# A change to a kernel

A Trainium2 kernel in Tile for eight cores. Each change is traced through the code before it is run; then its result is given, and at the end why.

## The inputs

From the reference program:

~~~python
D_MODEL = 1024
BATCH = 1
SEQ = 512
DEPTH = 2
CHUNK = 64
RMS_EPS = 1e-6
S5_WIDTH = 512
S5_GROUP_CH = 16
S5_GROUPS = S5_WIDTH // S5_GROUP_CH
S5_STATE = 64
ML_HEADS = 4
ML_HEAD_DIM = 128
ML_WIDTH = ML_HEADS * ML_HEAD_DIM
ML_CONV = 4
AB_IN = S5_WIDTH + 3 * ML_WIDTH
AB_OUT = S5_WIDTH + ML_WIDTH
SWA_Q_HEADS = 16
SWA_KV_HEADS = 2
SWA_GROUP = SWA_Q_HEADS // SWA_KV_HEADS
SWA_HEAD_DIM = 64
SWA_WINDOW = 128
SWA_WIN_CHUNKS = SWA_WINDOW // CHUNK
SWA_QKV = (SWA_Q_HEADS + 2 * SWA_KV_HEADS) * SWA_HEAD_DIM
N_REL_BUCKETS = 32
REL_MAX_DIST = 128
D_FF = 2816
FFN_CONV = 3
N_EVEN = (DEPTH + 1) // 2
N_ODD = DEPTH // 2
kernel_name = 'hybrid_s5_mlstm_swa_convffn'
~~~

The reference program's inputs, by name, type and shape, before any split over the cores:

~~~text
x: bfloat16 [1, 512, 1024]
rel_bias: bfloat16 [32, 16]
norm_mix_g: bfloat16 [2, 1024]
norm_ffn_g: bfloat16 [2, 1024]
norm_final_g: bfloat16 [1024]
ffn_w_up: bfloat16 [2, 1024, 5632]
ffn_conv_w: bfloat16 [2, 3, 2816]
ffn_conv_b: bfloat16 [2, 2816]
ffn_w_down: bfloat16 [2, 2816, 1024]
ab_w_in: bfloat16 [1, 1024, 2048]
s5_log_dt: bfloat16 [1, 32]
s5_a_re: bfloat16 [1, 32, 64]
s5_a_im: bfloat16 [1, 32, 64]
s5_b_re: bfloat16 [1, 32, 64, 16]
s5_b_im: bfloat16 [1, 32, 64, 16]
s5_c_re: bfloat16 [1, 32, 16, 64]
s5_c_im: bfloat16 [1, 32, 16, 64]
s5_d: bfloat16 [1, 512]
s5_w_glu: bfloat16 [1, 512, 512]
ml_conv_w: bfloat16 [1, 4, 512]
ml_conv_b: bfloat16 [1, 512]
ml_w_q: bfloat16 [1, 4, 128, 128]
ml_w_k: bfloat16 [1, 4, 128, 128]
ml_w_gates: bfloat16 [1, 1536, 8]
ml_b_gates: bfloat16 [1, 8]
ml_norm_g: bfloat16 [1, 512]
ab_w_out: bfloat16 [1, 1024, 1024]
swa_w_qkv: bfloat16 [1, 1024, 1280]
swa_b_qkv: bfloat16 [1, 1280]
swa_sinks: bfloat16 [1, 16]
swa_w_o: bfloat16 [1, 1024, 1024]
~~~

## The kernel

This version passes the check below. Parts that the changes do not touch are left out, as marked.

~~~python
import math
import ml_dtypes
import numpy as np
import concourse.bass as bass
from concourse import mybir
BF = mybir.dt.bfloat16
HF = mybir.dt.float16
F32 = mybir.dt.float32
I32 = mybir.dt.int32
ACT = mybir.ActivationFunctionType
OP = mybir.AluOpType
AX = mybir.AxisListType
ALL = ("core_a", "core_b", "hbm")
HEAD = ("core_a", "core_b")
def _tap(tc, name, ap):
    pass
def input_shard_spec():
    return {
        "ffn_conv_w": (None, None, ALL),
        "ffn_conv_b": (None, ALL),
        "ffn_w_down": (None, ALL, None),
        "s5_log_dt": (None, ALL),
# ... lines 23 to 40 left out
NTAU = 9
NREV = 8
NJ = 65
NN = NTAU + NREV + NJ
def _bucket(rel):
    nb, max_exact = 16, 8
    n = np.abs(rel)
    scaled = np.log(np.maximum(n, 1) / max_exact) / np.log(128 / max_exact) * (nb - max_exact)
    large = np.minimum(max_exact + scaled.astype(np.int32), nb - 1)
    return (rel > 0).astype(np.int32) * nb + np.where(n < max_exact, n, large)
# ... lines 51 to 74 left out
def kernel(tc, ins, outs):
    nc = tc.nc
    out = outs[0]
    V, A, T, G, SP = nc.vector, nc.scalar, nc.tensor, nc.gpsimd, nc.sync
# ... lines 79 to 85 left out
    with (
# ... lines 87 to 89 left out
        tc.tile_pool(name="dr", bufs=1, space=bass.MemoryType.DRAM) as DR,
    ):
        def psum():
            return PS.tile([128, 512], F32, name="ps", tag="ps")
        def psumb(dt=BF):
            return PS.tile([128, 1024], dt, name="psb", tag="ps")
        def tmpf():
            return WK.tile([128, 256], F32, name="tf", tag="tf", bufs=8)
        def tmpb(dt=HF):
            return WK.tile([128, 256], dt, name="tb16", tag="tb16", bufs=8)
        def prep(shape):
            return WK.tile(shape, F32, name="prep", tag="prep", bufs=6)
        def mm(o, l, r, start, stop):
            T.matmul(o, l, r, start=start, stop=stop)
        xo = W.tile([64, 1024], BF, name="xo")
        xv = ins["x"][0].rearrange("(h t) d -> h t d", h=2)
        SP.dma_start(out=xo[:], in_=xv[:, bass.ds(pid * 32, 32), :])
        cst = W.tile([128, 384], BF, name="cst")
        A.dma_start(out=cst[:], in_=c_dram[:, :])
        rows = W.tile([40, 128], BF, name="rows")
        A.dma_start(out=rows[0:16, :], in_=ins["norm_mix_g"][:, :].rearrange("l (d p) -> (l d) p", p=128))
        cf32 = W.tile([128, NN + 2], F32, name="cf32")
        A.dma_start(out=cf32[:], in_=f_dram[:, :])
        warm = W.tile([128, 1], F32, name="warm")
        V.memset(warm[:], 0.0)
        A.activation(warm[:], warm[:], ACT.Exp)
        def rep2(ap):
            return bass.AP(ap.tensor, ap.offset, [[64, 4], [0, 2], [1, 64]])
        r2 = W.tile([8, 128], BF, name="r2")
        G.dma_start(out=r2[0:4, :].rearrange("g (e s) -> g e s", e=2), in_=rep2(ins["s5_a_re"][0]))
        G.dma_start(out=r2[4:8, :].rearrange("g (e s) -> g e s", e=2), in_=rep2(ins["s5_a_im"][0]))
        ldt = W.tile([128, 4], BF, name="ldt")
        G.dma_start(out=ldt[:], in_=ins["s5_log_dt"][0:1, :].broadcast_to([128, 4]))
        bA = W.tile([128, 4, 16], BF, name="bA")
        bre = ins["s5_b_re"][0].rearrange("g p c -> p g c")
        bim = ins["s5_b_im"][0].rearrange("g p c -> p g c")
        G.dma_start(out=bA[0:64], in_=bre)
        G.dma_start(out=bA[64:128], in_=bim)
        WIN = W.tile([128, 8, 384], BF, name="WIN")
# ... lines 129 to 132 left out
        rows2 = W.tile([7, 128], BF, name="rows2")
# ... lines 134 to 144 left out
        bg = W.tile([8, 1], BF, name="bg")
        SP.dma_start(out=bg[:, :], in_=ins["ml_b_gates"][0].unsqueeze(1))
        sel = W.tile([16, 274], F32, name="sel")
        SP.dma_start(out=sel[:], in_=s_dram[:, :])
        cA = W.tile([64, 128], BF, name="cA")
        SP.dma_start(out=cA[:, 0:64], in_=ins["s5_c_re"][0].rearrange("g c p -> (g c) p"))
        SP.dma_start(out=cA[:, 64:128], in_=ins["s5_c_im"][0].rearrange("g c p -> (g c) p"))
        WQ = W.tile([128, 128], BF, name="WQ")
        WKk = W.tile([128, 128], BF, name="WKk")
        SP.dma_start(out=WQ[:], in_=ins["ml_w_q"][0, 0])
        SP.dma_start(out=WKk[:], in_=ins["ml_w_k"][0, 0])
        wg8 = W.tile([128, 3, 8], BF, name="wg8")
# ... lines 157 to 160 left out
        WGLU = W.tile([64, 8, 64], BF, name="WGLU")
        SP.dma_start(out=WGLU[:], in_=ins["s5_w_glu"][0].rearrange("(r p) c -> p r c", p=64))
        WOUT = W.tile([128, 1024], BF, name="WOUT")
# ... lines 164 to 166 left out
        fcr = W.tile([11, 352], BF, name="fcr")
        V.memset(fcr[:], 0.0)
        WUP = [W.tile([128, 8, 704], BF, name=f"wu{l}") for l in range(2)]
        WDN = [W.tile([128, 3, 1024], BF, name=f"wd{l}") for l in range(2)]
        WQKV = W.tile([128, 8, 320], BF, name="WQKV")
        WO = W.tile([128, 1024], BF, name="WO")
        hot = W.tile([32, 192], F32, name="hot")
        rb = W.tile([32, 2], BF, name="rb")
        snk = W.tile([128, 1], BF, name="snk")
        kvh = pid // 4
        def load_up(l):
            src = ins["ffn_w_up"][l].rearrange("(d p) c -> p d c", p=128)
            for d0 in range(0, 8, 4):
                SP.dma_start(out=WUP[l][:, d0:d0 + 4, 0:352], in_=src[:, d0:d0 + 4, bass.ds(pid * 352, 352)])
                SP.dma_start(out=WUP[l][:, d0:d0 + 4, 352:704], in_=src[:, d0:d0 + 4, bass.ds(pid * 352 + 2816, 352)])
        def load_dn(l):
            SP.dma_start(out=WDN[l][:, 0:2, :], in_=ins["ffn_w_down"][l, 0:256, :].rearrange("(m p) d -> p m d", p=128))
            SP.dma_start(out=WDN[l][0:96, 2, :], in_=ins["ffn_w_down"][l, 256:352, :])
        def load_rows3():
            SP.dma_start(out=fcr[0:6, :], in_=ins["ffn_conv_w"].rearrange("l j c -> (l j) c"))
            SP.dma_start(out=fcr[6:8, :], in_=ins["ffn_conv_b"][:, :])
            bq = ins["swa_b_qkv"]
            SP.dma_start(out=fcr[8:9, 0:128], in_=bq[:, bass.ds(pid * 128, 128)])
            for e in range(2):
                SP.dma_start(out=fcr[9:10, 64 * e:64 * e + 64], in_=bq[:, bass.ds(kvh * 64 + 1024, 64)])
            SP.dma_start(out=fcr[10:11, 0:64], in_=bq[:, bass.ds(kvh * 64 + 1152, 64)])
        def load_attn():
            src = ins["swa_w_qkv"][0].rearrange("(d p) c -> p d c", p=128)
            SP.dma_start(out=WQKV[:, :, 0:128], in_=src[:, :, bass.ds(pid * 128, 128)])
            SP.dma_start(out=WQKV[:, :, 128:192], in_=src[:, :, bass.ds(kvh * 64 + 1024, 64)])
            SP.dma_start(out=WQKV[:, :, 192:256], in_=src[:, :, bass.ds(kvh * 64 + 1024, 64)])
            SP.dma_start(out=WQKV[:, :, 256:320], in_=src[:, :, bass.ds(kvh * 64 + 1152, 64)])
            SP.dma_start(out=WO[:], in_=ins["swa_w_o"][0])
        def gate(dst, dep):
            V.tensor_copy(dst, dep)
        NX = 4
        xnb = [[W.tile([128, 8, 8, 32], HF, name=f"XN{i}{h}") for h in range(2)] for i in range(2)]
        pob = [[W.tile([128, 8, 8, 32], HF, name=f"PO{i}{h}") for h in range(2)] for i in range(1)]
        qib = [[W.tile([128, 8, 256], HF, name=f"QI{i}{h}") for h in range(2)] for i in range(2)]
        XN = [xnb[i % 2] for i in range(NX)]
        PO = [pob[0] for i in range(NX)]
        QI = [qib[i % 2] for i in range(NX)]
        GS = [W.tile([16, 256], F32, name=f"GS{h}") for h in range(2)]
        GR = [W.tile([16, 256], F32, name=f"GR{h}") for h in range(2)]
        G2 = [W.tile([64, 256], HF, name=f"G2{h}") for h in range(2)]
        GA = [qib[1][h][0:64] for h in range(2)]
        FS = [W.tile([128, 256], BF, name=f"FS{h}") for h in range(2)]
        FR = [xnb[0][h][:].rearrange("p r d t -> p r (d t)").bitcast(BF) for h in range(2)]
        idb = cst[:, 0:128]
        idh = W.tile([128, 128], HF, name="idh")
# ... lines 217 to 219 left out
        eyef = W.tile([128, 128], F32, name="eyef")
# ... lines 221 to 223 left out
        trif = W.tile([128, 128], F32, name="trif")
        G.tensor_copy(trif[:], trib)
        ones = W.tile([128, 128], BF, name="ones")
        V.memset(ones[:], 1.0)
        onesD = W.tile([128, 128], BF, name="onesD")
        V.memset(onesD[:], 1.0 / 1024)
        onesH = W.tile([128, 128], BF, name="onesH")
        V.memset(onesH[:], 1.0 / 128)
        onef = W.tile([128, 256], F32, name="onef")
        G.memset(onef[:], 1.0)
        XMB = W.tile([128, 515], HF, name="XMB")
        G.memset(XMB[:, 0:3], 0.0)
        U2 = [W.tile([128, 288], BF, name=f"U2{h}") for h in range(2)]
        for h in range(2):
            G.memset(U2[h][0:64, 0:32], 0.0)
        Wt = W.tile([128, 4, 8, 64], BF, name="Wt")
        V.memset(Wt[:], 0.0)
        Bpad = W.tile([128, 4, 192], BF, name="Bpad")
        V.memset(Bpad[:], 0.0)
        Z = W.tile([128, 4, 65], F32, name="Z")
        V.memset(Z[:, :, 0:1], 0.0)
        wrm = W.tile([128, 512], BF, name="wrm")
        V.memset(wrm[:], 0.0)
        def fill(n):
            p = psum()
            for i in range(n):
                mm(p[:], ones[:], wrm[:], i == 0, i == n - 1)
        hT = [W.tile([128, 8, 32], F32, name=f"hT{h}") for h in range(2)]
# ... lines 252 to 257 left out
        PRG = W.tile([128, 40], F32, name="PRG")
        PRF = W.tile([128, 3, 11], F32, name="PRF")
        V.memset(PRF[:, 2], 0.0)
        GROUPS = [list(range(8))]
# ... lines 262 to 264 left out
        with tc.collective(replica_groups=GROUPS, shared_outs=shared, sems=n_sems) as cc:
            free = list(cc.sems)
            def exchange(dst, src, dsta, **kw):
                s = free.pop(0)
                inc = cc.remote_dma_broadcast_einops(dst, src, remote_sem=s, **kw)
                cc.wait_inc(s, inc, acquire=[dsta])
            def weave(*gs):
                gs = list(gs)
                while gs:
                    for g in list(gs):
                        try:
                            next(g)
                        except StopIteration:
                            gs.remove(g)
            def b_sum(i, h):
                p = st["bp", h] = psum()
                for r in range(8):
                    mm(p[:, 0:256], idh[:], QI[i][h][:, r, :], r == 0, r == 7)
            def b_acc(h, gcol, dt=F32):
                hv = hT[h][:].rearrange("p d t -> p (d t)")
                V.tensor_tensor(hv, st["bp", h][:, 0:256], hv, op=OP.add)
                sq = st["nsq", h] = WK.tile([128, 8, 32], BF, name="sq")
                A.activation(sq[:], hT[h][:], ACT.Square)
                hg = st["nhg", h] = (tmpf() if dt == F32 else tmpb(dt))[:].rearrange("p (d t) -> p d t", d=8)
                V.tensor_tensor(hg, hT[h][:], PRG[:, gcol:gcol + 8].unsqueeze(2).broadcast_to([128, 8, 32]), op=OP.mult)
            def b_add(i, h, gcol, dt=F32):
                b_sum(i, h)
                b_acc(h, gcol, dt)
            def b_mean(h):
                p = st["nm", h] = psum()
                for d in range(8):
                    mm(p[:, 0:32], onesD[:], st["nsq", h][:, d, :], d == 0, d == 7)
            def b_chain(h):
                rs = st["nrs", h] = WK.tile([128, 1, 32], F32, name="rs")
                y, src = rs[:, 0, :], st["nm", h][:, 0:32]
                xh = WK.tile([128, 32], F32, name="nx32")
                u = WK.tile([128, 32], F32, name="nu32")
                V.tensor_scalar(xh[:], src, 1e-6, 0.5, op0=OP.add, op1=OP.mult)
                yield
                V.tensor_scalar(y.bitcast(I32), xh[:].bitcast(I32), -0.5, float(0x5F3759DF - (1 << 22)), op0=OP.mult, op1=OP.add)
                yield
                for _ in range(2):
                    V.tensor_tensor(u[:], y, y, op=OP.mult)
                    yield
                    V.tensor_tensor(u[:], u[:], xh[:], op=OP.mult)
                    yield
                    V.scalar_tensor_tensor(y, u[:], 1.5, y, op0=OP.subtract, op1=OP.mult)
                    yield
            def b_norm(h):
                b_mean(h)
                weave(b_chain(h))
            def b_scale(h, dst):
                V.tensor_tensor(dst, st["nhg", h], st["nrs", h][:].broadcast_to([128, 8, 32]), op=OP.mult)
            def b_send(i, h):
                xs = tmpb()
                b_scale(h, xs[:].rearrange("p (d t) -> p d t", d=8))
                exchange(XN[i][h][:].rearrange("p r d t -> p r (d t)"), xs[:],
                         XN[i][h][:], repeat="R p f -> S p R f")
# ... lines 323 to 339 left out
            def xpart(i, h):
                po = PO[i][h]
                exchange(QI[i][h][:], po[:].rearrange("p s d t -> p s (d t)"), QI[i][h][:], rearrange="R p S f -> S p R f")
            EN = mybir.EngineType
            MAN = {EN.PE, EN.Activation, EN.DVE, EN.Pool}
# ... lines 345 to 350 left out
            for h in range(2):
                sq_.append(WK.tile([128, 8, 32], BF, name="sq"))
# ... lines 353 to 358 left out
            for h in range(2):
# ... lines 360 to 362 left out
                xh_.append(WK.tile([128, 32], F32, name="nx32"))
                u_.append(WK.tile([128, 32], F32, name="nu32"))
                rs_.append(WK.tile([128, 1, 32], F32, name="rs"))
                xs_.append(tmpb())
            nl = cf32[:, 0:NN]
            NP = NTAU + NREV
            MAGIC = 12582912.0
            are = W.tile([128, 4], F32, name="are")
            V.tensor_scalar(are[:], pr2[:, 0:4], -1e-4, None, op0=OP.min)
            aim = W.tile([128, 4], F32, name="aim")
            V.tensor_copy(aim[:], pr2[:, 4:8])
            dtt = W.tile([128, 4], F32, name="dtt")
            A.activation(dtt[:], ldt[:], ACT.Exp)
            rd = W.tile([128, 4, 1], F32, name="rd")
            V.tensor_tensor(rd[:, :, 0], are[:], dtt[:], op=OP.mult)
            th = W.tile([128, 4, 1], F32, name="th")
            V.scalar_tensor_tensor(th[:, :, 0], aim[:], 1.0 / (2 * math.pi), dtt[:], op0=OP.mult, op1=OP.mult)
            mag = W.tile([128, 4, NP], F32, name="mag")
# ... lines 381 to 393 left out
            for h in range(2):
                V.tensor_tensor(xs_[h][:].rearrange("p (d t) -> p d t", d=8), hg_[h], rs_[h][:].broadcast_to([128, 8, 32]), op=OP.mult)
                exchange(XN[0][h][:].rearrange("p r d t -> p r (d t)"), xs_[h][:], XN[0][h][:], repeat="R p f -> S p R f")
            fill(9)
            def bc16(t):
                return t[:].unsqueeze(2).broadcast_to([128, 4, 16])
            def b4(t, n):
                return t[:].unsqueeze(2).broadcast_to([128, 4, n, 16])
            def m4(t, lo, n):
                return t[:, :, lo:lo + n].unsqueeze(3).broadcast_to([128, 4, n, 16])
            def sc1(lo, n, E):
                tn, kk = prep([128, 2, 4, n]), prep([128, 2, 4, n])
                V.tensor_tensor(tn[:, 0], th[:].broadcast_to([128, 4, n]), nl[:, lo:lo + n].unsqueeze(1).broadcast_to([128, 4, n]), op=OP.mult)
                if E is A:
                    A.activation(tn[:, 1], tn[:, 0], ACT.Copy, bias=0.25)
                    A.activation(kk[:], tn[:], ACT.Copy, bias=MAGIC)
                else:
                    V.tensor_scalar(tn[:, 1], tn[:, 0], 0.25, None, op0=OP.add)
                    V.tensor_scalar(kk[:], tn[:], MAGIC, None, op0=OP.add)
                return tn, kk
            def sc2(t, n, name):
                tn, kk = t
                f = "p a g n -> p (a g n)"
                V.scalar_tensor_tensor(tn[:].rearrange(f), kk[:].rearrange(f), MAGIC, tn[:].rearrange(f), op0=OP.subtract, op1=OP.subtract)
                o = W.tile([128, 2, 4, n], F32, name=name)
                A.activation(o[:], tn[:], ACT.Sin, scale=-2 * 3.1415925)
                return o[:, 0], o[:, 1]
# ... lines 421 to 423 left out
            bgf = W.tile([8, 1], F32, name="bgf")
# ... lines 425 to 430 left out
            PR2 = W.tile([128, 7], F32, name="PR2")
            V.tensor_copy(PR2[:], p[:, 0:7])
            hp2 = W.tile([128, 7], F32, name="hp2")
            V.tensor_scalar(hp2[:], PR2[:], 0.5, None, op0=OP.mult)
            p25 = W.tile([128, 1], F32, name="p25")
            V.tensor_scalar(p25[:], PR2[:, 6:7], 0.25, None, op0=OP.mult)
            DML = W.tile([128, 4, 128], HF, name="DML")
# ... lines 438 to 440 left out
            t1 = W.tile([128, 4], F32, name="t1")
            t2 = W.tile([128, 4], F32, name="t2")
            rden = W.tile([128, 4], F32, name="rden")
# ... lines 444 to 448 left out
            KT = W.tile([128, 512], HF, name="KT")
            QT = W.tile([128, 512], HF, name="QT")
            VN = W.tile([128, 4, 128], HF, name="VN")
            OG = W.tile([128, 512], HF, name="OG")
            YY = W.tile([128, 512], HF, name="YY")
            Mb = W.tile([128, 512], F32, name="Mb")
            acol = W.tile([128, 4], F32, name="acol")
            st = {}
            def xk(i, h, d):
                return XN[i][h][:, :, d, :]
            def proj(h, lo):
                p = psum()
                for d in range(8):
                    mm(p[:, 0:256].rearrange("p (r t) -> p r t", r=8), WIN[:, d, lo:lo + 128], xk(0, h, d), d == 0, d == 7)
                return p
            def s1x(h):
                px = proj(h, 128)
                A.copy(XMB[:, 3 + 256 * h:259 + 256 * h], px[:, 0:256])
            def s1u(h):
                hs = 256 * h
                pu = st["pu", h] = proj(h, 0)
            def s1w(h):
                hs = 256 * h
                pu = st["pu", h]
                pus = pu[0:64, 0:256].rearrange("p (j s) -> p s j", s=8)
                A.activation(OG[64:128, hs:hs + 256], pu[64:128, 0:256], ACT.Tanh, scale=0.5)
                V.tensor_copy(U2[h][0:64, 32:288].rearrange("p (s j) -> p s j", s=8), pus)
                A.copy(U2[h][64:128, 0:256].rearrange("p (s j) -> p s j", s=8), pus)
                V.tensor_scalar(OG[64:128, hs:hs + 256], OG[64:128, hs:hs + 256], 1.0, hp2[64:128, 5:6], op0=OP.add, op1=OP.mult)
            def s1v(h):
                pv = proj(h, 256)
                st["vT", h] = tmpb()
                A.copy(st["vT", h][:], pv[:, 0:256])
            def s1c(h):
                hs = 256 * h
                pc = psum()
                for j in range(4):
                    mm(pc[:, 0:256], DML[:, j, :], XMB[:, hs + j:hs + j + 256], j == 0, j == 3)
                tz = tmpf()
                A.activation(tz[:], pc[:, 0:256], ACT.Tanh, bias=hp2[:, 4:5], scale=0.5)
                zz = tmpf()
                V.tensor_scalar(zz[:], pc[:, 0:256], PR2[:, 4:5], None, op0=OP.add)
                xc = st["xc", h] = tmpb()
                V.scalar_tensor_tensor(xc[:], tz[:], 1.0, zz[:], op0=OP.add, op1=OP.mult)
            def s1q(h):
                hs = 256 * h
                xc = st["xc", h]
                pq = psum()
                mm(pq[:, 0:256], WQ[:], xc[:], True, True)
                mm(pq[:, 256:512], WKk[:], xc[:], True, True)
                A.activation(QT[:, hs:hs + 256], pq[:, 0:256], ACT.Copy, scale=0.5)
                V.tensor_scalar(KT[:, hs:hs + 256], pq[:, 256:512], 0.5, None, op0=OP.mult)
            def s1g(h):
                hs = 256 * h
                vT = st["vT", h]
                pg = psum()
                mm(pg[0:16, 0:256], wg16[:, 2].rearrange("p s a -> p (s a)"), vT[:], True, False)
                mm(pg[0:16, 0:256], wg16[:, 0].rearrange("p s a -> p (s a)"), QT[:, hs:hs + 256], False, False)
                mm(pg[0:16, 0:256], wg16[:, 1].rearrange("p s a -> p (s a)"), KT[:, hs:hs + 256], False, True)
                V.tensor_scalar(GS[h][:], pg[0:16, 0:256], bg4[:], None, op0=OP.add)
                exchange(GR[h][:], GS[h][:], GR[h][:], rearrange="R (S a) t -> S (R a) t")
            def s1n(h):
                vT = st["vT", h]
                pt = psumb(HF)
                for e in range(2):
                    T.transpose(pt[:, e * 128:(e + 1) * 128], vT[:, e * 128:(e + 1) * 128], idh[:])
                A.copy(VN[:, 2 * h:2 * h + 2, :], pt[:, 0:256].rearrange("p (e v) -> p e v", e=2))
            sbB = W.tile([128, 4, 16], F32, name="sbB")
            V.tensor_scalar(sbB[0:64], bA[64:128], sgn[0:64], None, op0=OP.mult)
            V.tensor_scalar(sbB[64:128], bA[0:64], sgn[64:128], None, op0=OP.mult)
            mc = W.tile([128, 4, NP], F32, name="mc")
            V.tensor_tensor(mc[:], mag[:], cosP, op=OP.mult)
            ms = W.tile([128, 4, NP], F32, name="ms")
            V.tensor_tensor(ms[:], mag[:], sinP, op=OP.mult)
            nr = W.tile([128, 4], F32, name="nr")
            V.tensor_scalar(nr[:], mc[:, :, 1], -1.0, None, op0=OP.add)
            qr = W.tile([128, 4], F32, name="qr")
            qi = W.tile([128, 4], F32, name="qi")
            t3 = W.tile([128, 4], F32, name="t3")
            t4 = W.tile([128, 4], F32, name="t4")
# ... lines 529 to 548 left out
            bg4 = W.tile([16, 1], F32, name="bg4")
# ... lines 550 to 554 left out
            wg16 = W.tile([128, 3, 8, 2], BF, name="wg16")
# ... lines 556 to 560 left out
            Cc = W.tile([128, 4, 16], F32, name="Cc")
            Cs = W.tile([128, 4, 16], F32, name="Cs")
            nsg = W.tile([128, 1], F32, name="nsg")
# ... lines 564 to 567 left out
            Bc = W.tile([128, 4, 16], F32, name="Bc")
            Bs = W.tile([128, 4, 16], F32, name="Bs")
            tb = W.tile([128, 4, 16], F32, name="tb")
            tc2 = W.tile([128, 4, 16], F32, name="tc2")
# ... lines 572 to 577 left out
            RR = W.tile([128, 4, 9, 16], BF, name="RR")
            RM = W.tile([128, 4, 9, 16], BF, name="RM")
# ... lines 580 to 615 left out
            SL = W.tile([128, 4, 4, 128], BF, name="SL")
            SM = W.tile([128, 4, 4, 128], BF, name="SM")
# ... lines 618 to 628 left out
            r8 = W.tile([128, 4, 32], F32, name="r8")
            V.tensor_copy(r8[:], mag[:, :, 8:9].broadcast_to([128, 4, 32]))
            def s2a(h):
                ps = st["ps", h] = psum()
                for w_, base in ((SL, 0), (SM, 128)):
                    for g in range(4):
                        for i in range(4):
                            mm(ps[:, base + g * 32:base + g * 32 + 32], w_[:, g, i, :], U2[h][:, (2 * i + 1) * 32:(2 * i + 2) * 32], i == 0, i == 3)
            def s2z(h):
# ... lines 638 to 649 left out
                zc = st["zc", h] = WK.tile([128, 4, 32], BF, name="zc")
                zs = st["zs", h] = WK.tile([128, 4, 32], BF, name="zs")
# ... lines 652 to 655 left out
            def s2b(h):
                zc, zs = st["zc", h], st["zs", h]
                py = st["py", h] = psum()
                for n, tau in enumerate((1, 3, 5, 7)):
                    mm(py[0:64, (tau - 1) * 32:256], KP[:, n, :], U2[h][:, 0:(9 - tau) * 32], n == 0, False)
                pi = psum()
                for g in range(4):
                    o = pi[0:32, g * 128:(g + 1) * 128].rearrange("p (t c) -> p t c", t=8)
                    mm(o, zc[:, g, :], RR[:, g, 1:9, :], True, False)
                    mm(o, zs[:, g, :], RM[:, g, 1:9, :], False, True)
                YI = st["YI", h] = WK.tile([32, 8, 4, 16], BF, name="YI")
                A.copy(YI[:].rearrange("p t g c -> p g t c"), pi[0:32, :].rearrange("p (g t c) -> p g t c", g=4, t=8))
            def s2c(h):
                py, YI = st["py", h], st["YI", h]
                for t in range(8):
                    mm(py[0:64, t * 32:(t + 1) * 32], YI[:, t].rearrange("p g c -> p (g c)"), idb[0:32, 0:32], False, t == 7)
                sq = st["gsq", h] = tmpf()[0:64, :]
                A.activation(sq, py[0:64, 0:256], ACT.Square, scale=4.0)
            def s2g(h):
                sq, py = st["gsq", h], st["py", h]
                y = py[0:64, 0:256]
                V.tensor_scalar(sq, sq, 0.044715, 1.0, op0=OP.mult, op1=OP.add)
                V.tensor_tensor(sq, sq, y, op=OP.mult)
                A.activation(sq, sq, ACT.Tanh, scale=4 * math.sqrt(2 / math.pi))
            def s2h(h):
                sq, py = st["gsq", h], st["py", h]
                y = py[0:64, 0:256]
                V.scalar_tensor_tensor(G2[h][:], sq, 1.0, y, op0=OP.add, op1=OP.mult)
                exchange(GA[h], G2[h][:], GA[h], repeat="R p f -> S p R f")
            Fc = W.tile([128, 4], F32, name="Fc")
            em = W.tile([128, 4], F32, name="em")
            ab = W.tile([128, 4], F32, name="gab")
            ig = W.tile([128, 4], F32, name="gig")
            ls = W.tile([128, 4], F32, name="gls")
            pl = W.tile([128, 3], F32, name="gpl")
            def s3a():
                pg = psum()
                for t in range(4):
                    mm(pg[:, 2 * t:2 * t + 2], GR[t // 2][:, (t % 2) * 128:(t % 2) * 128 + 128], sel[:, 272:274], True, True)
                pgv = pg[:, 0:8].rearrange("p (t a) -> p t a", a=2)
                A.activation(ab[:], pgv[:, :, 1], ACT.Abs)
                A.activation(ab[:], ab[:], ACT.Exp, scale=-1.0)
                A.activation(ab[:], ab[:], ACT.Ln, bias=1.0)
                V.tensor_copy(ig[:], pgv[:, :, 0])
                V.scalar_tensor_tensor(ls[:], pgv[:, :, 1], 0.0, ab[:], op0=OP.min, op1=OP.subtract)
                V.tensor_tensor_scan(pl[:], onef[:, 0:3], ls[:, 0:3], 0.0, op0=OP.mult, op1=OP.add)
            def s3b():
                pF = psum()
                mm(pF[:, 0:4], trif[:], ls[:], True, False)
                mm(pF[:, 1:4], onef[:, 0:128], pl[:], False, True)
                V.tensor_tensor(acol[:], ig[:], pF[:, 0:4], op=OP.subtract)
                V.tensor_copy(Fc[:], pF[:, 0:4])
            def s3p():
                pab = psum()
                for t in range(4):
                    mm(pab[:, t * 128:(t + 1) * 128], acol[:, t:t + 1].broadcast_to([128, 128]), eyef[:], True, True)
                for h in range(2):
                    hs = 256 * h
                    V.tensor_tensor_scan(Mb[:, hs:hs + 256], onef[:], pab[:, hs:hs + 256], 0.0 if h == 0 else Mb[:, 255:256], op0=OP.mult, op1=OP.max)
            def s3m():
                pe = psum()
                for t in range(4):
                    mm(pe[:, t:t + 1], Mb[0:1, t * 128:(t + 1) * 128], onef[0:1, 0:1], True, True)
                V.tensor_tensor(em[:], pe[:, 0:4], Fc[:], op=OP.add)
                A.activation(em[:], em[:], ACT.Exp, scale=-2.0)
            def s3d(h):
                hs = 256 * h
                for t in range(2 * h + 2):
                    c0 = 128 if t == 2 * h + 1 else 0
                    D = tmpf()
                    V.tensor_scalar(D[:, c0:256], Mb[:, hs + c0:hs + 256], acol[:, t:t + 1], 0.0, op0=OP.subtract, op1=OP.max)
                    Db = st["D", h, t] = WK.tile([128, 256], HF, name="Db", tag="Db", bufs=6)
                    A.activation(Db[:, c0:256], D[:, c0:256], ACT.Exp, scale=-1.0)
                    yield
                for t in range(2 * h, 2 * h + 2):
                    c0 = 128 * (t - 2 * h)
                    Db = st["D", h, t]
                    V.tensor_tensor(Db[:, c0:c0 + 128], Db[:, c0:c0 + 128], trib, op=OP.mult)
                    yield
            def s3s(h):
                hs = 256 * h
                for t in range(2 * h + 2):
                    c0 = 128 if t == 2 * h + 1 else 0
                    pS = st["pS", h, t] = psum()
                    mm(pS[:, c0:256], KT[:, t * 128:(t + 1) * 128], QT[:, hs + c0:hs + 256], True, True)
            def s3w(h, lo=0, hi=None):
                for t in range(lo, 2 * h + 2 if hi is None else hi):
                    c0 = 128 if t == 2 * h + 1 else 0
                    Wm = st["Wm", h, t] = WK.tile([128, 256], HF, name="Wm", tag="Wm", bufs=6)
                    V.scalar_tensor_tensor(Wm[:, c0:256], st["pS", h, t][:, c0:256], 128 ** -0.5, st["D", h, t][:, c0:256], op0=OP.mult, op1=OP.mult)
            def s3t(h):
                pn, pd = st["pn", h], st["pd", h] = psum(), psum()
                nt = 2 * h + 2
                for t in range(nt):
                    c0 = 128 if t == 2 * h + 1 else 0
                    Wm = st["Wm", h, t]
                    mm(pn[:, c0:256], VN[:, t, :], Wm[:, c0:256], t == 0, t == nt - 1)
                    for e in range(c0 // 128, 2):
                        mm(pd[:, e:e + 1], Wm[:, e * 128:(e + 1) * 128], ones[:, 0:1], t == 0 and e == 0, t == nt - 1)
            def s3k(h):
                pn, pd = st["pn", h], st["pd", h]
                sq = tmpb(BF)
                A.activation(sq[:], pn[:, 0:256], ACT.Square)
                pm = st["pm", h] = psum()
                for e in range(2):
                    mm(pm[:, e:e + 1], sq[:, e * 128:(e + 1) * 128], onesH[:, 0:1], True, True)
                dd = st["dd", h] = WK.tile([128, 2], F32, name="dd")
                A.activation(dd[:], pd[:, 0:2], ACT.Square)
            def s3n(h):
                dd, pm = st["dd", h], st["pm", h]
                y = st["cf", h] = WK.tile([128, 2], F32, name="cf")
                u = WK.tile([128, 2], F32, name="nu2")
                V.tensor_tensor(dd[:], dd[:], em[:, 2 * h:2 * h + 2], op=OP.max)
                yield
                V.scalar_tensor_tensor(dd[:], dd[:], 1e-6, pm[:, 0:2], op0=OP.mult, op1=OP.add)
                yield
                V.tensor_scalar(dd[:], dd[:], 1e-36, 1e36, op0=OP.max, op1=OP.min)
                yield
                V.tensor_scalar(y[:].bitcast(I32), dd[:].bitcast(I32), -0.5, float(0x5F3759DF), op0=OP.mult, op1=OP.add)
                yield
                V.tensor_scalar(dd[:], dd[:], 0.5, None, op0=OP.mult)
                for _ in range(2):
                    V.tensor_tensor(u[:], y[:], y[:], op=OP.mult)
                    yield
                    V.tensor_tensor(u[:], u[:], dd[:], op=OP.mult)
                    yield
                    V.scalar_tensor_tensor(y[:], u[:], 1.5, y[:], op0=OP.subtract, op1=OP.mult)
                    yield
            def s3f(h):
                hs = 256 * h
                pn, cf = st["pn", h], st["cf", h]
                hi = slice(64, 128)
                pc = psum()
                for e in range(2):
                    mm(pc[hi, e * 128:(e + 1) * 128], cf[:, e:e + 1].broadcast_to([128, 64]), eyef[:], True, True)
                og = tmpf()
                V.tensor_tensor(og[hi], pc[hi, 0:256], OG[hi, hs:hs + 256], op=OP.mult)
                V.tensor_tensor(YY[hi, hs:hs + 256], pn[hi, 0:256], og[hi], op=OP.mult)
            def s4a(h):
                s4a_p(h)
                s4a_v(h)
            def s4a_p(h):
                pz = psum()
                for r in range(8):
                    mm(pz[0:64, 0:256], WGLU[:, r, :], GA[h][:, r, :], r == 0, r == 7)
                tg = st["tg"] = tmpf()[0:64]
                A.activation(tg, pz[0:64, 0:256], ACT.Tanh)
            def s4a_v(h):
                hs, tg = 256 * h, st["tg"]
                V.scalar_tensor_tensor(YY[0:64, hs:hs + 256].rearrange("p (j s) -> p s j", s=8),
                                       tg.rearrange("p (s j) -> p s j", s=8), 1.0,
                                       G2[h][:].rearrange("p (s j) -> p s j", s=8), op0=OP.add, op1=OP.mult)
            def s4b(h):
                hs = 256 * h
                send_partials(0, h, lambda k, d: WOUT[:, d * 128:(d + 1) * 128], lambda k: YY[:, hs:hs + 256], 1, (0, 2), h == 1)
            s3a()
            A.preload_act_table_set("exp_and_others")
            s2a(0)
            s3b()
            p = psum()
            pk = p[:, 0:256].rearrange("p (t g c) -> p t g c", t=4, g=4)
            for g in range(4):
                mm(pk[:, :, g, :], Bpad[:, g, 64:192], RR[:, g, 1:8:2, :], True, False)
                mm(pk[:, :, g, :], Bpad[:, g, 0:128], RR[:, g, 0:8:2, :], False, True)
            KP = W.tile([128, 4, 64], BF, name="KP")
            A.copy(KP[0:64], p[0:64, 0:256].rearrange("p (t c) -> p t c", t=4))
            A.copy(KP[64:128, 1:4, :], p[64:128, 64:256].rearrange("p (t c) -> p t c", t=3))
            weave(s2z(0))
            V.scalar_tensor_tensor(KP[64:128, 0, :], idb[64:128, 64:128], p25[64:128], p[64:128, 0:64], op0=OP.mult, op1=OP.add)
            s3p()
            s2a(1)
            s2b(0)
            s3s(0)
            fill(2)
            d0 = s3d(0)
            next(d0)
            next(d0)
            s2c(0)
            rbf = W.tile([32, 2], F32, name="rbf")
            V.tensor_copy(rbf[:], rb[:])
            snf = W.tile([128, 1], F32, name="snf")
            V.tensor_copy(snf[:], snk[:])
            p = psum()
            mm(p[0:2, 0:192], rbf[:], hot[:], True, True)
            fr = W.tile([2, 192], BF, name="fr")
            A.copy(fr[:], p[0:2, 0:192])
            fd = DR.tile([2, 192], BF, name="fd")
            SP.dma_start(out=fd[:], in_=fr[:])
            HK = W.tile([128, 128], BF, name="HK")
            for e in range(2):
                src = fd[e:e + 1, 0:128]
                hank = bass.AP(src.tensor, src.offset, [[1, 64], [1, 128]])
                SP.dma_start(out=HK[64 * e:64 * e + 64, :], in_=hank)
            AK = W.tile([128, 576], HF, name="AK")
            G.memset(AK[:, 0:64], 0.0)
            AQ = W.tile([128, 512], HF, name="AQ")
            AV = W.tile([128, 8, 64], HF, name="AV")
            AVT = W.tile([64, 576], HF, name="AVT")
            G.memset(AVT[:, 0:64], 0.0)
            p = psumb()
            T.transpose(p[:, 0:40], rows[:, :], idb[0:40, 0:40])
            V.tensor_copy(PRG[:, 16:40], p[:, 16:40])
            NBF = W.tile([128, 3, 8], F32, name="NBF")
            p = psumb()
            for m in range(3):
                n = 128 if m < 2 else 96
                T.transpose(p[0:n, m * 16:m * 16 + 11], fcr[:, m * 128:m * 128 + n], idb[0:11, 0:11])
            for m in range(3):
                n = 128 if m < 2 else 96
                V.tensor_copy(PRF[0:n, m], p[0:n, m * 16:m * 16 + 11])
                V.tensor_scalar(NBF[0:n, m], p[0:n, m * 16:m * 16 + 8], 0.5, None, op0=OP.mult)
            GB = [[W.tile([128, 514], HF, name=f"GB{m}") for m in range(3)]] * 2
            for m in range(3):
                G.memset(GB[0][m][:, 0:2], 0.0)
            DF = [W.tile([128, 3, 3, 128], HF, name=f"DF{l}") for l in range(2)]
            def build_df(l):
                G.tensor_tensor(DF[l][:], idh[:].unsqueeze(1).unsqueeze(1).broadcast_to([128, 3, 3, 128]),
                                PRF[:, :, 3 * l:3 * l + 3].unsqueeze(3).broadcast_to([128, 3, 3, 128]), op=OP.mult)
            s2g(0)
            weave(d0)
            s3w(0)
            s2h(0)
            build_df(0)
            s3m()
            fill(3)
            z1 = s2z(1)
            next(z1)
            s3t(0)
            fill(2)
            s3k(0)
            fill(1)
            next(z1)
            next(z1)
            weave(s3n(0), z1)
            d1 = s3d(1)
            s4a(0)
            s2b(1)
            next(d1)
            next(d1)
            s3f(0)
            s2c(1)
            s3s(1)
            s2g(1)
            s4b(0)
            next(d1)
            next(d1)
            s2h(1)
            s3w(1, 0, 2)
            weave(d1)
            s3w(1, 2, 4)
            fill(6)
            s3t(1)
            b_sum(0, 0)
            s3k(1)
            p = psum()
            mm(p[:, 0:128], flipb, HK[:], True, True)
            B1 = W.tile([128, 1, 128], F32, name="B1")
            A.copy(B1[:, 0, :], p[:, 0:128])
            B0 = W.tile([128, 128], F32, name="B0")
            G.tensor_copy(B0[:], B1[:, 0, :])
            G.memset(B0[:, 0:64], -1e30)
            b_acc(0, 16)
            s4a_p(1)
            b_mean(0)
            weave(s3n(1), b_chain(0))
            b_send(1, 0)
            s4a_v(1)
            s3f(1)
            s4b(1)
            xpart(0, 1)
            build_df(1)
            fill(1)
            KN = (128, 128, 96)
            def up(l, h, lo, n):
                p = psum()
                for d in range(8):
                    mm(p[0:n, 0:256].rearrange("p (r t) -> p r t", r=8), WUP[l][:, d, lo:lo + n], xk(1 + 2 * l, h, d), d == 0, d == 7)
                return p
            def fg(l, h, m):
                n, hs = KN[m], 256 * h
                p = up(l, h, m * 128, n)
                A.copy(GB[l][m][0:n, 2 + hs:258 + hs], p[0:n, 0:256])
            def fv(l, h, m):
                st["fv", m] = up(l, h, 352 + m * 128, KN[m])
            def fc(l, h, m):
                n, hs = KN[m], 256 * h
                p = psum()
                for j in range(3):
                    mm(p[0:n, 0:256], DF[l][0:n, m, j, 0:n], GB[l][m][0:n, hs + j:hs + j + 256], j == 0, j == 2)
                t = tmpb()
                A.activation(t[0:n], p[0:n, 0:256], ACT.Tanh, bias=NBF[0:n, m, 6 + l:7 + l], scale=0.5)
                z = tmpb()
                A.activation(z[0:n], p[0:n, 0:256], ACT.Identity, bias=PRF[0:n, m, 6 + l:7 + l])
                st["ft", m], st["fz", m] = t, z
            def fz(m):
                n = KN[m]
                g = st["fgz", m] = WK.tile([128, 256], HF, name=f"fz{m}")
                V.scalar_tensor_tensor(g[0:n], st["ft", m][0:n], 1.0, st["fz", m][0:n], op0=OP.add, op1=OP.mult)
            def fa(m):
                n = KN[m]
                a = st["fa", m] = WK.tile([128, 256], HF, name=f"fa{m}")
                V.scalar_tensor_tensor(a[0:n], st["fv", m][0:n, 0:256], 0.5, st["fgz", m][0:n], op0=OP.mult, op1=OP.mult)
            def fd_(l, h):
                send_partials(1 + 2 * l, h, lambda k, d: WDN[l][0:KN[k], k, d * 128:(d + 1) * 128], lambda k: st["fa", k][0:KN[k], :], 3)
            def nop(*a):
                pass
            def lift(f, *args):
                f(*args)
                yield
            def ffn(l, h, b0, b1, chain, b2, b3=nop):
                for m in range(3):
                    fg(l, h, m)
                b0()
                for m in range(3):
                    fc(l, h, m)
                fv(l, h, 0)
                b1()
                ch = chain()
                next(ch)
                next(ch)
                fz(0)
                next(ch)
                next(ch)
                fz(1)
                next(ch, None)
                next(ch, None)
                fv(l, h, 1)
                fa(0)
                fz(2)
                weave(ch)
                b2()
                fa(1)
                fv(l, h, 2)
                b3()
                fa(2)
                fd_(l, h)
            def aproj(h, lo, n):
                p = psum()
                for d in range(8):
                    mm(p[0:n, 0:256].rearrange("p (r t) -> p r t", r=8), WQKV[:, d, lo:lo + n], xk(2, h, d), d == 0, d == 7)
                return p
            def aq(h):
                p = aproj(h, 0, 128)
                A.activation(AQ[:, 256 * h:256 * h + 256], p[:, 0:256], ACT.Identity, bias=PRF[:, 0, 8:9])
            def ak(h):
                p = aproj(h, 128, 128)
                A.activation(AK[:, 64 + 256 * h:320 + 256 * h], p[:, 0:256], ACT.Identity, bias=PRF[:, 0, 9:10])
            def av(h):
                p = aproj(h, 256, 64)
                A.activation(AVT[:, 64 + 256 * h:320 + 256 * h], p[0:64, 0:256], ACT.Identity, bias=PRF[0:64, 0, 10:11])
            def asc(h):
                hs = 256 * h
                pS = psum()
                for c in range(4):
                    for e in range(2):
                        r = slice(64 * e, 64 * e + 64)
                        mm(pS[r, c * 128:(c + 1) * 128], AQ[r, hs + 64 * c:hs + 64 * c + 64], AK[r, hs + 64 * c:hs + 64 * c + 128], True, True)
                S = st["aS"] = WK.tile([128, 4, 128], F32, name="aS", tag="aS", bufs=1)
                pSv = pS[:].rearrange("p (c k) -> p c k", c=4)
                mx = st["amx"] = WK.tile([128, 4], F32, name="amx")
                if h == 0:
                    V.scalar_tensor_tensor(S[:, 0, :], pSv[:, 0, :], 0.125, B0[:], op0=OP.mult, op1=OP.add)
                    V.scalar_tensor_tensor(S[:, 1, :], pSv[:, 1, :], 0.125, B1[:, 0, :], op0=OP.mult, op1=OP.add)
                else:
                    V.scalar_tensor_tensor(S[:, 0:2], pSv[:, 0:2], 0.125, B1[:].broadcast_to([128, 2, 128]), op0=OP.mult, op1=OP.add)
                for x in range(2):
                    c = slice(2 * x, 2 * x + 2)
                    if x:
                        V.scalar_tensor_tensor(S[:, c], pSv[:, c], 0.125, B1[:].broadcast_to([128, 2, 128]), op0=OP.mult, op1=OP.add)
                    V.tensor_reduce(mx[:, c], S[:, c], axis=AX.X, op=OP.max)
                    V.tensor_scalar(mx[:, c], mx[:, c], snf[:], -1.0, op0=OP.max, op1=OP.mult)
            def aex(h, part):
                S, mx = st["aS"], st["amx"]
                if part == 0:
                    st["aden"] = WK.tile([128, 4], F32, name="aden")
                    st["aP"] = WK.tile([128, 4, 128], HF, name="aP")
                    st["aes"] = WK.tile([128, 4], F32, name="aes")
                else:
                    A.activation(st["aes"][:], mx[:], ACT.Exp, bias=snf[:])
                for c in ((0, 1) if part == 0 else (2, 3)):
                    A.activation(st["aP"][:, c, :], S[:, c, :], ACT.Exp, bias=mx[:, c:c + 1], accum_out=st["aden"][:, c:c + 1])
            def avt(h):
                hs = 256 * h
                pw = psumb(HF)
                for c in range(4):
                    T.transpose(pw[:, c * 64:(c + 1) * 64], AVT[:, hs + 64 * c:hs + 64 * c + 128], idh[0:64, 0:64])
                A.copy(AV[:, 4 * h:4 * h + 4, :], pw[:, 0:256].rearrange("p (c v) -> p c v", c=4))
            def adn(h):
                den, es, Pm = st["aden"], st["aes"], st["aP"]
                rdn = WK.tile([128, 4, 1], F32, name="ardn")
                for x in range(2):
                    c = slice(2 * x, 2 * x + 2)
                    V.tensor_tensor(den[:, c], den[:, c], es[:, c], op=OP.add)
                    yield
                    V.reciprocal(rdn[:, c, 0], den[:, c])
                    yield
                    V.tensor_tensor(Pm[:, c], Pm[:, c], rdn[:, c].broadcast_to([128, 2, 128]), op=OP.mult)
                    yield
            def atr(h):
                PT = st["aPT"] = WK.tile([128, 4, 128], HF, name="aPT")
                for x in range(2):
                    pT = psumb(HF)
                    for c in range(2):
                        T.transpose(pT[:, c * 128:(c + 1) * 128], st["aP"][:, 2 * x + c, :], idh[:])
                    V.tensor_copy(PT[:, 2 * x:2 * x + 2, :], pT[:, 0:256].rearrange("p (c q) -> p c q", c=2))
            def apv(h):
                po = psum()
                for c in range(4):
                    for e in range(2):
                        mm(po[64 * e:64 * e + 64, c * 64:(c + 1) * 64], AV[:, 4 * h + c, :], st["aPT"][:, c, 64 * e:64 * e + 64], True, True)
                oT = st["aoT", h] = tmpb()
                A.copy(oT[:], po[:, 0:256])
            def awo(h):
                send_partials(2, h, lambda k, d: WO[:, d * 128:(d + 1) * 128], lambda k: st["aoT", h][:], 1)
            def f_mean(h):
                p = st["nm", h] = psum()
                for q in range(4):
                    for d in range(8):
                        mm(p[32 * q:32 * q + 32, 0:1], st["nsq", h][:, d, :], onesD[:, 0:1], d == 0, d == 7)
            def f_tr(h):
                p = st["fp", h] = psumb(HF)
                for d in range(8):
                    q, e = d // 2, d % 2
                    T.transpose(p[32 * q:32 * q + 32, e * 128:(e + 1) * 128], st["nhg", h][:, d, :], idh[:])
            def f_chain(h):
                y = st["nrs", h] = WK.tile([128, 1], F32, name="fy")
                xh = WK.tile([128, 1], F32, name="fx")
                u = WK.tile([128, 1], F32, name="fu")
                V.tensor_scalar(xh[:], st["nm", h][:, 0:1], 1e-6, 0.5, op0=OP.add, op1=OP.mult)
                yield
                V.tensor_scalar(y[:].bitcast(I32), xh[:].bitcast(I32), -0.5, float(0x5F3759DF - (1 << 22)), op0=OP.mult, op1=OP.add)
                yield
                for _ in range(2):
                    V.tensor_scalar(u[:], y[:], y[:], xh[:], op0=OP.mult, op1=OP.mult)
                    yield
                    V.scalar_tensor_tensor(y[:], u[:], 1.5, y[:], op0=OP.subtract, op1=OP.mult)
                    yield
            def f_out(h):
                A.activation(FS[h][:], st["fp", h][:, 0:256], ACT.Copy, scale=st["nrs", h][:])
                exchange(FR[h], FS[h][:], FR[h], repeat="R p f -> S p R f")
                for q in range(4):
                    eng = SP if q % 2 == 0 else A
                    eng.dma_start(out=out[0, 256 * h:256 * h + 256, 256 * q:256 * q + 256].rearrange("(r t) f -> t r f", r=8),
                                  in_=FR[h][32 * q:32 * q + 32, :, :])
            def attn(h, i, o, gcol, xo_):
                aq(h)
                ak(h)
                av(h)
                asc(h)
                b_sum(i, o)
                aex(h, 0)
                b_acc(o, gcol)
                aex(h, 1)
                avt(h)
                fill(4)
                b_mean(o)
                fill(3)
                weave(b_chain(o), adn(h))
                fill(4)
                b_send(xo_, o)
                atr(h)
                apv(h)
                awo(h)
            ffn(0, 0, lambda: b_add(0, 1, 16), lambda: b_mean(1), lambda: b_chain(1), lambda: b_send(1, 1))
            ffn(0, 1, lambda: b_add(1, 0, 8), lambda: b_mean(0), lambda: b_chain(0), lambda: b_send(2, 0))
            attn(0, 1, 1, 8, 2)
            attn(1, 2, 0, 24, 3)
            ffn(1, 0, lambda: b_add(2, 1, 24), lambda: b_mean(1), lambda: b_chain(1), lambda: b_send(3, 1))
            ffn(1, 1, lambda: b_add(3, 0, 32, HF), lambda: f_mean(0), lambda: f_chain(0), nop, lambda: (f_tr(0), f_out(0)))
            fill(12)
            b_add(3, 1, 32, HF)
            f_mean(1)
            f_tr(1)
            weave(f_chain(1))
            f_out(1)
            man.__exit__(None, None, None)
~~~

## The check

Each version is built for the chip and then run in the instruction-level simulator with its race detector on. The run must end, and the outputs must be finite and agree with the reference within bounds. A version can fail by a data race, a semaphore race, a deadlock, NaN or inf, wrong values, a read of memory that it has not written, or a refusal by the build. The simulator fills memory that was never written with NaN and refuses most reads of bytes that still belong to an earlier tile. Tile gives a tile its slot at its first write; tiles of one tag take their slots in the order in which the code first writes them, while other ready work may be reordered; a deadlock over slots is found when the kernel is built.

## Change 1, to the kernel above

~~~diff
--- before.py
+++ after.py
@@ -917,10 +917,12 @@
             b_acc(0, 16)
             s4a_p(1)
             b_mean(0)
+            fill(8)
             weave(s3n(1), b_chain(0))
             b_send(1, 0)
             s4a_v(1)
             s3f(1)
+            fill(4)
             s4b(1)
             xpart(0, 1)
             build_df(1)
@@ -950,7 +952,7 @@
             def fz(m):
                 n = KN[m]
                 g = st["fgz", m] = WK.tile([128, 256], HF, name=f"fz{m}")
-                V.scalar_tensor_tensor(g[0:n], st["ft", m][0:n], 1.0, st["fz", m][0:n], op0=OP.add, op1=OP.mult)
+                G.scalar_tensor_tensor(g[0:n], st["ft", m][0:n], 1.0, st["fz", m][0:n], op0=OP.add, op1=OP.mult)
             def fa(m):
                 n = KN[m]
                 a = st["fa", m] = WK.tile([128, 256], HF, name=f"fa{m}")
@@ -968,26 +970,22 @@
                 b0()
                 for m in range(3):
                     fc(l, h, m)
+                    fz(m)
                 fv(l, h, 0)
                 b1()
                 ch = chain()
-                next(ch)
-                next(ch)
-                fz(0)
-                next(ch)
-                next(ch)
-                fz(1)
+                for _ in range(4):
+                    next(ch)
+                fa(0)
                 next(ch, None)
                 next(ch, None)
                 fv(l, h, 1)
-                fa(0)
-                fz(2)
+                fa(1)
                 weave(ch)
+                fv(l, h, 2)
+                fa(2)
                 b2()
-                fa(1)
-                fv(l, h, 2)
                 b3()
-                fa(2)
                 fd_(l, h)
             def aproj(h, lo, n):
                 p = psum()
~~~

### Trace

1. The diff, in order.
 a. `fill(8)` after `b_mean(0)`: one `ps` tile, eight PE matmuls of `ones` on `wrm`.
 b. `fill(4)` between `s3f(1)` and `s4b(1)`: one more `ps` tile, four matmuls.
 c. `fz`: the multiply moves from `V` to `G`. It reads `st["ft", m]` and `st["fz", m]` (tag `tb16`) and writes tag `fz{m}`.
 d. `ffn`: `fz(m)` joins the `fc` loop. The chain takes four bare steps in a row, then `fa(0)`; `fa(1)`, `fv(2)` and `fa(2)` move ahead of `b2()` and `b3()`; `fd_` stays last.

2. Hunk a, slots. `fill` takes `p = psum()` and runs `mm(p[:], ones[:], wrm[:], i == 0, i == n - 1)`. For n = 8, trip 0 has start, trips 1 to 6 neither flag, trip 7 stop. The output is 512 fp32, which is 2 KiB and exactly one bank. Both operands have memsets far earlier. Can the tile starve for a slot? `ps` tiles with later readers at that point are `pn` and `pd` of h=1 (read by `s3f`), `pm` (read by `s3n`) and `nm` of h=0 (read by `b_chain`): four. `bp` had its last reader in `b_acc(0, 16)`, `pz` in the Tanh of `s4a_p(1)`, and the flip product in `A.copy(B1...)`; all stand before the fill and none depends on it. The fill is the fifth tile. Earlier, `s3s(1)` writes four `pS` tiles while `py` of h=1 still awaits `s2h(1)`, so the pool already has to hold at least five. The bank is the fill's own while it is live, so its start flag, which the Trainium skill says clears bits across the whole 2 KiB bank, touches no open group.

3. Hunk b. After `s3f(1)` the readers of `pn` and `pc` are already issued on V, and `nm` was read in the chain. `fill(4)` has start on trip 0 and stop on trip 3. `s4b(1)` follows with new tiles of its own. `send_partials` is left out, but its place relative to its own inputs is unchanged. The fill consumes nothing that `s4b` produces, so no wait circle forms.

4. Hunk c, legality. Does GpSimd touch PSUM here? In `fc`, `t = tmpb()` and `z = tmpb()` come from `WK`, and `g` is `WK.tile([128, 256], HF, ...)`. The PSUM tile `p` is read only by the two `A.activation` calls. The PSUM operand `st["fv", m]` belongs to `fa`, still on V. So the skill's ban on GpSimd in PSUM is met. Shapes are [128, 256] for m = 0 and 1 and [96, 256] for m = 2, all from partition 0. Operands are fp16 with an immediate 1.0, add then mult. Whether the builder offers `scalar_tensor_tensor` on `G` is not shown by any printed line: `G` elsewhere has `tensor_tensor`, `tensor_copy` and `memset`. The Trainium skill does not forbid that operation on GpSimd. It does state that a two-input op is about twice as slow there, which is cost only. This stays the one legality doubt.

5. Hunk c, ordering. `fa(m)` reads `st["fgz", m]` on V, written by G: a RAW dependency across engines on a tile Tile tracks. `fz(m)` reads ACT's two outputs, also tracked. When a `tb16` slot is rewritten by a later `tmpb()`, the WAR is against a Pool read instead of a DVE read, and the release depends on all accessors. The skill warns that consecutive Pool instructions do not order the eight Q7 cores; here no `fz` reads what an earlier Pool instruction wrote on other partitions, for each is elementwise on its own partitions and its inputs come from ACT. In `fc`, `PRF` and `DF` are read by ACT and PE and unaffected.

6. Hunk d, definitions before reads. Trip m=0: `fc(0)` sets `st["ft", 0]` and `st["fz", 0]`, then `fz(0)` sets `st["fgz", 0]`. Trips 1 and 2 do the same. `fv(l, h, 0)` sets `st["fv", 0]`, and `fa(0)` comes after it; `fv(1)` precedes `fa(1)`; `fv(2)` precedes `fa(2)`. `fd_` reads `st["fa", k]` for k = 0..2, all set.

7. Hunk d, generators. `b_chain` yields 2 + 2×3 = 8 times: four bare `next`, two with default, and `weave` takes the last two and the end. `f_chain` yields 2 + 2×2 = 6 times: four bare, two more, and `weave` takes the end. No bare `next` meets StopIteration. In both, the final statement of the chain runs before `weave` returns, hence before `b2()`; `b_scale` and `f_out` therefore read a finished `nrs`.

8. Hunk d, tag counts. `tb16` has eight slots. In the last `ffn`, `b_add(3, 0, 32, HF)` takes one slot until `f_tr(0)` in `b3`, now after `fa(2)`. `fc` takes six more, each pair last read by its own `fz`. That is seven at most, and Pool now frees them earlier than before. `fz{m}` is read by `fa(m)` in the same call, so the next call's `fz(m)` waits only on an earlier `fa(m)`. PSUM: `nm`, `fv0`, then `fv1`, `fv2`, each consumed by the `fa` placed directly after it (with `fp` only afterwards); earlier code held no fewer.

9. Hunk d, exchanges. Does the later `b_send` change what remote writes overwrite? The order of `exchange` calls is still `b_send`, then whatever `fd_` sends. In ffn(0, 0), `up` reads `XN[1][0]` = `xnb[1][0]` while `b_send(1, 1)` writes `xnb[1][1]`. In ffn(0, 1) reads are `xnb[1][1]`, writes `xnb[0][0]`. In ffn(1, 0) reads are `xnb[1][0]`, writes `xnb[1][1]`. In ffn(1, 1) `b2` is `nop` and `f_out(0)` writes `FR[0]`, a view of `xnb[0][0]`, while `up` reads `xnb[1][1]`. Moving all `up` reads ahead of the send only widens the distance. A peer that runs ahead to overwrite `xnb[1][0]` in `attn(1, ...)` has first received partials from this core's `fd_(0, 0)`, whose inputs depend on every `up` there.

10. Could Pool in program order create a circle? An `fz(m)` needs only work issued earlier in the text, and the exchanges before it precede it on every core alike. Every wait points backward in the text.

11. Values: `(t + 1) * z` then `0.5 * fv * g` is the same arithmetic with the same fp16 rounding at the output.

12. Weighing. No race, starvation or changed value follows from the printed lines. The riskiest new access is `G.scalar_tensor_tensor` feeding `fa` on V; the tile `g` from `WK.tile` closes its order and memory. A builder refusal of that operation on `G` remains the chief residual risk. The forecast is a pass.

Verdict before the run: it passes the check (chance of passing: 78 in 100).

### Result

The version was refused by the build.

~~~text
ValueError: I-1200: Engine Pool is invalid for TensorScalarPtr instruction. Must be DVE. A scalar_tensor_tensor runs only on the Vector engine (DVE), and the compiler refuses the program. Use nc.vector.scalar_tensor_tensor
~~~

## Trying a fix

Step 4's doubt, kept in step 12, is the fault: I-1200 refuses Pool for TensorScalarPtr, from `G.scalar_tensor_tensor` in `fz`, its only printed use on `G`. Two `G.tensor_tensor` calls, a form `build_df` already uses, keep `fz` on Pool, with `onef` supplying 1.0.

~~~diff
--- before.py
+++ after.py
@@ -953,5 +953,6 @@
                 n = KN[m]
                 g = st["fgz", m] = WK.tile([128, 256], HF, name=f"fz{m}")
-                G.scalar_tensor_tensor(g[0:n], st["ft", m][0:n], 1.0, st["fz", m][0:n], op0=OP.add, op1=OP.mult)
+                G.tensor_tensor(g[0:n], st["ft", m][0:n], onef[0:n, :], op=OP.add)
+                G.tensor_tensor(g[0:n], g[0:n], st["fz", m][0:n], op=OP.mult)
             def fa(m):
                 n = KN[m]
~~~

Both calls use the instruction and the fp16 and fp32 mix that `build_df` already has. No tile is added, `onef` is [128, 256] of ones, and each Q7 core rereads only its own partitions of `g`. New is one fp16 rounding of the tanh plus 1.0, about one part in 2048, which the bounds should take. The refusal may have hidden a slot or exchange fault in the reordered `ffn`; the trace's counts speak against one. Chance of passing: 82 in 100.

The patched version passed the check.

The pass confirms that `fz` may stay on Pool as two `G.tensor_tensor` calls, and that neither the reordered `ffn` nor the fills hid a second fault that the check finds; the patched version was not run on a chip. It cures the fault and adds no order beyond the new pair's own. It gives up the single instruction and adds one fp16 rounding. Only the first of the two calls has the fp16 and fp32 mix of `build_df`; in the second every operand is fp16. `V.scalar_tensor_tensor` was another mend, at the price of the move to Pool.

## Why change 1 failed

The rule comes from the build's message: an engine takes only the operations that it offers, and the one behind `scalar_tensor_tensor` is offered by the Vector engine alone. Operands, shapes and order do not enter into it. Before the change these lines were safe because `fz`, like every other printed use of the operation, was issued on `V`.

On a chip. The build refuses this version, so no program exists and nothing reaches a chip.

The trace in hindsight. Step 4 went wrong. It saw the right place: "Whether the builder offers `scalar_tensor_tensor` on `G` is not shown by any printed line". It then went on from "The Trainium skill does not forbid that operation on GpSimd", an inference that the message refutes, and step 12 kept the refusal only as a residual risk under a forecast of a pass. The printed code gave a hint: before the change every printed `scalar_tensor_tensor` is issued on `V`, while `G` gets `memset`, `tensor_copy`, `tensor_tensor` and DMA starts.

Step 8 counts a single `b_add` slot of `tb16` plus six. `b_send(3, 1)` in the call before the last also takes a `tb16` tile, and the body of `send_partials`, which `fd_` calls, is left out, so seven is a count within one call only. The patched version adds no tile and passed, so the slots sufficed.

Step 2 is also wrong in a detail. It lists `pd` of h=1 as still to be read by `s3f`, but `s3f` reads `pn` and `cf`; the last reader of `pd` is the Square in `s3k(1)`, which stands before the fill. Three `ps` tiles with later readers remain there, `pn`, `pm` and `nm`, and the fill is the fourth, so the conclusion of that step is not harmed.

To carry over. When a change moves an instruction to another engine, as here from the Vector engine to GpSimd, check that this very operation is allowed there; if no other line of the kernel issues it on that engine and no page lists it for that engine, count a build refusal as the leading risk, even where operands and order are sound.
